# A change to a kernel

A Trainium2 kernel in Tile. Each change is traced through the code before it is run; then its result is given, and at the end why.

## The inputs

From the reference program:

~~~python
D_MODEL = 2048
BATCH = 1
SEQ = 256
DEPTH = 1
EPS = 1e-6
ROPE_THETA = 10000.0
Q_BLOCK = 128
MLA_HEADS = 8
MLA_Q_RANK = 768
MLA_KV_RANK = 512
MLA_NOPE = 128
MLA_ROPE = 64
MLA_V = 128
MLA_QK = MLA_NOPE + MLA_ROPE
DIFF_HEADS = 8
DIFF_HD = 64
DIFF_VD = 2 * DIFF_HD
PEER_HEADS = 8
PEER_NKEYS = 128
PEER_EXPERTS = PEER_NKEYS * PEER_NKEYS
PEER_QDIM = 256
PEER_HALF = PEER_QDIM // 2
PEER_TOPK = 16
PEER_CHUNK = 128
OFF_CQ = 0
OFF_CKV = OFF_CQ + MLA_Q_RANK
OFF_KR = OFF_CKV + MLA_KV_RANK
OFF_DQ = OFF_KR + MLA_ROPE
OFF_DK = OFF_DQ + DIFF_HEADS * 2 * DIFF_HD
OFF_DV = OFF_DK + DIFF_HEADS * 2 * DIFF_HD
OFF_GATE = OFF_DV + DIFF_HEADS * DIFF_VD
IN_COLS = OFF_GATE + 2 * D_MODEL
DEPTH_2 = 2
RET_HEADS = 4
RET_HEAD_DIM = D_MODEL // 2 // RET_HEADS
RET_WIDTH = RET_HEADS * RET_HEAD_DIM
CONV_WIDTH = D_MODEL - RET_WIDTH
CONV_K = 3
RET_CHUNK = 128
EVEN_IN = 4 * RET_WIDTH + 4 * CONV_WIDTH
ATTN_HEAD_DIM = 64
ATTN_Q_HEADS = D_MODEL // ATTN_HEAD_DIM
WINDOW = 128
def setup_inputs(seed=0):
    out = dict(first_inputs(seed))
    for name, value in second_inputs(seed + 1).items():
        if name != "x":
            out[name + "_2"] = value
    return out
def setup_inputs(seed=0):
    import zlib
    import numpy as np
    out = dict(_drawn_inputs(seed))
    spreads = {}
    factors = {'b_gate': 4.206,
     'g_cq': 5.305,
     'g_ckv': 3.95,
     'od_norm_w_2': 8.0,
     'od_q_norm_w_2': 8.0,
     'od_k_norm_w_2': 8.0,
     'od_sinks_2': 56.242}
    for name, (base, spread) in spreads.items():
        noise = np.random.default_rng([zlib.crc32(name.encode()), seed]).standard_normal(out[name].shape)
        drawn = base * np.exp(spread * noise) if base else spread * noise
        out[name] = __import__('jax').numpy.asarray(drawn.astype(out[name].dtype))
    for name, factor in factors.items():
        out[name] = (out[name] * factor).astype(out[name].dtype)
    return out
~~~

## The kernel

This version passes the check below. Parts that the changes do not touch are left out, as marked.

~~~python
import math
from collections import deque
from contextlib import ExitStack
import numpy as np
import concourse.bacc as bacc
import concourse.bass as bass
import concourse.tile as tile
from concourse import mybir
from concourse.bass_utils import run_bass_kernel_spmd
from concourse.masks import make_identity
F32 = mybir.dt.float32
F32R = mybir.dt.float32r
F16 = mybir.dt.float16
U32 = mybir.dt.uint32
AF = mybir.ActivationFunctionType
ALU = mybir.AluOpType
AX = mybir.AxisListType
PSUM = bass.MemoryType.PSUM
P = 128
T = 256
D = 2048
EPS = 1e-6
NEG = -1e30
LAMBDA_INIT = 0.8 - 0.6 * math.exp(-0.3 * 0)
GAINS = [("g_norm1", 16), ("g_cq", 6), ("g_ckv", 4), ("g_norm2", 16), ("g_final", 16),
         ("ev_norm", 16), ("od_norm", 16), ("g_subln", 1)]
GOFF = {}
_o = 0
for _n, _k in GAINS:
    GOFF[_n] = _o
    _o += _k
NGAIN = _o
LOOK = 3
VPE = 1024
class Builder:
    def __init__(self, tc, d, ctx):
        self.tc, self.nc, self.d, self.ctx = tc, tc.nc, d, ctx
        pool = lambda name, bufs, **kw: ctx.enter_context(tc.tile_pool(name=name, bufs=bufs, **kw))
        self.cst = pool("cst", 1)
        self.sl = pool("sl", 1)
        self.rawp = pool("rawp", 4)
        self.hip = pool("hip", 4)
        self.lop = pool("lop", 4)
        self.evp = pool("evp", 6)
        self.smp = pool("smp", 4)
        self.accp = pool("accp", 4, space=PSUM)
        self.trp = pool("trp", 2, space=PSUM)
        self.sdp = pool("sdp", 2, space=PSUM)
        self.queue = deque()
        self.hook = None
        self.tasks = []
        self.credit = 0.0
        self.now = 0
        self.seq = 0
        self.plan = []
        self.ready = {}
        self.nprep = 0
        self.ncons = 0
    def slot(self, tag, shape, dt=F32, name=None):
        return self.sl.tile(shape, dt, tag=tag, name=name or tag)
    def pair(self, tag, dt, name):
        t = self.slot(tag, [P, 32, T], dt, name=name)
        return t[:, 0:16], t[:, 16:32]
    def ev(self, shape=(P, 512), dt=F32):
        return self.evp.tile(list(shape), dt, tag="ev", name="ev")
    def at(self, shape=(P, 512), dt=F32):
        return self.atp.tile(list(shape), dt, tag="at", name="at")
    def acc(self):
        return self.accp.tile([P, 512], F32, tag="acc", name="acc")
    def tr(self):
        return self.trp.tile([P, 512], F32, tag="tr", name="tr")
    def sd(self):
        return self.sdp.tile([P, 512], F32, tag="sd", name="sd")
    def small(self, n, tag, dt=F32, bufs=None):
        return self.smp.tile([P, n], dt, tag=tag, name=tag, **({"bufs": bufs} if bufs else {}))
    def add_plan(self, w):
        nb, kc, _, kk, n = w.shape
        step = 2 if n <= 512 else 1
        for b in range(nb):
            for c in range(kc):
                for k0 in range(0, kk, step):
                    self.plan.append((w[b, c][:, k0:min(kk, k0 + step)], min(step, kk - k0), n))
    def prep(self, upto):
        nc = self.nc
        while self.nprep < min(upto, len(self.plan)):
            src, ks, n = self.plan[self.nprep]
            raw = self.rawp.tile([P, ks, n], F32, tag="raw", name="raw")
            nc.sync.dma_start(raw, src)
            hi = self.hip.tile([P, ks, n], F32R, tag="hi", name="hi")
            lo = self.lop.tile([P, ks, n], F32R, tag="lo", name="lo")
            nc.scalar.activation(hi, raw, AF.Copy)
            nc.vector.tensor_tensor(lo, raw, hi.bitcast(F32), op=ALU.subtract)
            self.ready[self.nprep] = [(hi[:, k], lo[:, k]) for k in range(ks)]
            self.nprep += 1
    def next_part(self):
        self.prep(self.ncons + 1 + LOOK)
        parts = self.ready.pop(self.ncons)
        self.ncons += 1
        return parts
    def spawn(self, gen, label=""):
        if gen is None:
            return
        self.seq += 1
        self.advance([gen, 0, self.seq, label, True], new=True)
    def later(self, fn, label=""):
        self.seq += 1
        self.queue.append((fn, self.seq, label))
    def advance(self, task, new=False):
        try:
            wait = next(task[0])
            task[1] = self.now + (wait or 1)
            if new:
                self.tasks.append(task)
        except StopIteration:
            if not new:
                self.tasks.remove(task)
    def tick(self, rate=0.0):
        self.now += 1
        for task in list(self.tasks):
            if task[1] <= self.now:
                self.advance(task)
        self.credit = min(self.credit + rate, 2.0)
        while self.credit >= 1.0 and self.queue:
            fn, seq, label = self.queue[0]
            if any(t[2] < seq and t[4] for t in self.tasks):
                break
            self.credit -= 1.0
            self.queue.popleft()
            self.advance([fn(), 0, seq, label, False], new=True)
    def settle(self):
        while any(t[4] for t in self.tasks):
            self.tick()
    def flush(self, label=None):
        busy = lambda: (any(label is None or t[3] == label for t in self.tasks)
                        or any(label is None or l == label for _, _, l in self.queue))
        while busy():
            self.tick(1.0)
    def dense(self, w, lhs, evac, rate=0.5):
        nc = self.nc
        nb, kc, _, kk, n = w.shape
        for b in range(nb):
            accs = [self.acc() for _ in range(2)]
            k = 0
            while k < kc * kk:
                if b == 0 and k >= (kc - 1) * kk:
                    self.settle()
                for wh, wl in self.next_part():
                    for t in range(2):
                        xh, xl = lhs(k, t)
                        o = accs[t][:, :n]
                        nc.tensor.matmul(o, xh, wh, start=(k == 0), stop=False)
                        nc.tensor.matmul(o, xh, wl, start=False, stop=False)
                        nc.tensor.matmul(o, xl, wh, start=False, stop=(k == kc * kk - 1))
                    k += 1
                self.tick(rate)
                if self.hook:
                    self.hook()
            for t in range(2):
                self.spawn(evac(b, t, accs[t][:, :n]))
# ... lines 160 to 173 left out
    def transpose4(self, row, n=4):
        ps = self.tr()
        for j in range(n):
            self.nc.tensor.transpose(ps[:, j * P:(j + 1) * P], row[:, j * P:(j + 1) * P], self.ident)
        return ps.rearrange("p (k t) -> p k t", t=P)[:, :n]
    def split_evac(self, ps, hi, lo, gain=None, scale=1.0, row_gain=None):
        nc = self.nc
        n = ps.shape[1]
# ... lines 182 to 192 left out
    def row_to_lhs(self, row, HI, LO, kt, t, n=4, gain=None, scale=1.0):
        ps = self.transpose4(row, n)
        s = slice(t * P, (t + 1) * P)
        self.split_evac(ps, HI[:, kt:kt + n, s], LO[:, kt:kt + n, s],
                        None if gain is None else gain[:, kt:kt + n], scale)
    def rope(self, u, H, half, cos, sin, out):
        nc = self.nc
        w = H * 2 * half
        v = lambda a: a.rearrange("p (h s d) -> p h s d", s=2, d=half)
        m1, m2 = self.at([P, w]), self.at([P, w])
        cb = cos.unsqueeze(1).to_broadcast([P, 2 * H, half])
        sb = sin.unsqueeze(1).to_broadcast([P, 2 * H, half])
        f = lambda a: a.rearrange("p (h d) -> p h d", d=half)
        nc.vector.tensor_tensor(f(m1), f(u), cb, op=ALU.mult)
        nc.vector.tensor_tensor(f(m2), f(u), sb, op=ALU.mult)
        self.rope_combine(m1, m2, half, out)
    def rope_combine(self, m1, m2, half, out):
        nc = self.nc
        v = lambda a: a.rearrange("p (h s d) -> p h s d", s=2, d=half)
        a, b = v(m1), v(m2)
        nc.vector.tensor_tensor(out[:, :, 0], a[:, :, 0], b[:, :, 1], op=ALU.subtract)
        nc.vector.tensor_tensor(out[:, :, 1], a[:, :, 1], b[:, :, 0], op=ALU.add)
    def softmax_bank(self, ps, nh, W, mask, scale, sink=None):
# ... lines 216 to 235 left out
        if sink is not None:
            es = self.small(nh, "sm_es")
            nc.vector.tensor_tensor(es, sink, nm, op=ALU.add)
            nc.scalar.activation(es, es, AF.Exp)
            nc.vector.tensor_tensor(sm, sm, es, op=ALU.add)
        rr = self.small(nh, "sm_r")
        nc.vector.reciprocal(rr, sm)
        return s, rr
    def p_transposed(self, p, n=4):
        flat = p.rearrange("p h w -> p (h w)")
        ps = self.tr()
        for j in range(n):
            self.nc.tensor.transpose(ps[:, j * P:(j + 1) * P], flat[:, j * P:(j + 1) * P], self.ident)
        pT = self.at([P, n, P])
        self.nc.scalar.activation(pT, ps.rearrange("p (k t) -> p k t", t=P)[:, :n], AF.Copy)
        return pT
    def load(self, tile_, src):
        self.nc.gpsimd.dma_start(tile_, src)
    def cload(self, name, shape, dt=F32, pool=None):
        t = (pool or self.cst).tile(shape, dt, tag=name, name=name)
        self.load(t, self.d[name])
        return t
    def bload(self, name, n, pool=None):
        t = (pool or self.cst).tile([P, n], F32, tag=name, name=name)
        self.load(t, self.d[name].to_broadcast([P, n]))
        return t
    def build(self):
        nc, d = self.nc, self.d
        for w in ("w_ckvq", "w_kr", "w_ukv", "w_uq", "w_dqkv", "w_gate", "w_oa", "w_out1", "w_qp"):
            if w == "w_oa":
                wa, wb = d["w_oa"], d["w_ob"]
                for b in range(4):
                    for ww in (wa, wb):
                        self.add_plan(ww[b:b + 1])
            else:
                self.add_plan(d[w])
        for w in ("ev_in", "ev_out", "od_in", "od_out"):
            self.add_plan(d[w])
        cst = self.cst
        self.mhalf = cst.tile([P, 8], F32, tag="mhalf", name="mhalf")
        nc.gpsimd.memset(self.mhalf, -0.5)
        self.ident = cst.tile([P, P], F32, tag="ident", name="ident")
        make_identity(nc, self.ident)
        wz = cst.tile([P, 512], F16, tag="wz", name="wz")
        nc.vector.memset(wz, 0.0)
        wp = self.sd()
        for _ in range(14):
            nc.tensor.matmul(wp, wz[:, :P], wz, start=True, stop=True)
        self.block1()
        self.peer()
        self.even()
        self.odd()
    def stat_sum(self, ss4, tag):
        out = self.cst.tile([P, 2], F32, tag=tag + "_ss", name=tag + "_ss")
        self.nc.vector.tensor_reduce(out, ss4, axis=AX.X, op=ALU.add)
        return out
    def block1(self):
        nc, d, cst = self.nc, self.d, self.cst
        ph = ExitStack()
        ppool = ph.enter_context(self.tc.tile_pool(name="ph1", bufs=1))
        self.atp = ph.enter_context(self.tc.tile_pool(name="at1", bufs=8))
        gains = cst.tile([P, NGAIN], F32, tag="gains", name="gains")
        nc.sync.dma_start(gains, d["gains"])
        G = lambda n: gains[:, GOFF[n]:GOFF[n] + dict(GAINS)[n]]
        self.G = G
        h1 = self.pair("A", F32R, "h1")
        h1h, h1l = h1
        xt_all = self.slot("B", [P, 16, T], name="xt")
# ... lines 304 to 313 left out
        ss1 = cst.tile([P, 2], F32, tag="ss1", name="ss1")
        xr = self.slot("D", [P, 2, D])
        nc.sync.dma_start(xr, d["x"])
        junk = self.slot("G", [P, 2, D], name="junk")
        for t in range(2):
            nc.scalar.activation(junk[:, t], xr[:, t], AF.Square, accum_out=ss1[:, t:t + 1])
        r1 = cst.tile([P, 2], F32, tag="r1", name="r1")
# ... lines 321 to 327 left out
        lq = ppool.tile([P, 4, 64], F32, tag="lq", name="lq")
        self.load(lq.rearrange("p a b -> p (a b)"), d["lambda_qk"].to_broadcast([P, 256]))
        lp = ppool.tile([P, 2, 64], F32, tag="lp", name="lp")
        lqv = lq.rearrange("p (a b) c -> p a b c", b=2)
        nc.vector.tensor_tensor(lp, lqv[:, :, 0], lqv[:, :, 1], op=ALU.mult)
        ls = ppool.tile([P, 2], F32, tag="ls", name="ls")
        nc.vector.tensor_reduce(ls, lp, axis=AX.X, op=ALU.add)
        nc.scalar.activation(ls, ls, AF.Exp)
        nlam = ppool.tile([P, 1], F32, tag="nlam", name="nlam")
# ... lines 337 to 341 left out
        cgain = cst.tile([P, 10], F32, tag="cgain", name="cgain")
        nc.vector.tensor_copy(cgain[:, 0:4], G("g_ckv"))
        nc.vector.tensor_copy(cgain[:, 4:10], G("g_cq"))
        ssl = cst.tile([P, 2, 3], F32, tag="ssl", name="ssl")
        rkv = cst.tile([P, 2], F32, tag="rkv", name="rkv")
        rq = cst.tile([P, 2], F32, tag="rq", name="rq")
# ... lines 348 to 351 left out
        def ev_lat(b, t, ps):
            row = self.ev()
            nc.scalar.activation(row, ps, AF.Copy, scale=r1[:, t:t + 1])
            j = self.ev()
            nc.scalar.activation(j, row, AF.Square, accum_out=ssl[:, t, b:b + 1])
            yield 2
            self.row_to_lhs(row, clh, cll, 4 * b, t, 4, cgain)
# ... lines 359 to 375 left out
        sq = cst.tile([P, 2], F32, tag="sq", name="sq")
        nc.vector.tensor_tensor(sq, ssl[:, :, 1], ssl[:, :, 2], op=ALU.add)
        self.rsqrt(rq, sq, 2, 768)
        def to_T(row, dst, n, t):
            tp = self.transpose4(row, n)
            nc.vector.tensor_copy(dst[:, :, t * P:(t + 1) * P], tp)
        def ev_ukv(b, t, ps):
            if b < 2:
                row = self.ev()
                nc.scalar.activation(row, ps, AF.Copy, scale=rkv[:, t:t + 1])
                yield 2
                to_T(row, knT[:, 4 * b:4 * b + 4], 4, t)
            else:
                nc.scalar.activation(vM[:, t, (b - 2) * 512:(b - 1) * 512], ps, AF.Copy, scale=rkv[:, t:t + 1])
        def ev_uq(b, t, ps):
            row = self.ev()
            nc.scalar.activation(row, ps, AF.Copy, scale=rq[:, t:t + 1])
            if b < 2:
                yield 2
                to_T(row, qnT[:, 4 * b:4 * b + 4], 4, t)
            else:
                rr = self.ev()
                self.rope(row, 8, 32, cos64[:, t], sin64[:, t],
                          rr.rearrange("p (h s d) -> p h s d", h=8, s=2))
                yield 2
                to_T(rr, qrT, 4, t)
# ... lines 402 to 405 left out
        def mla_unit(t, h0, nh):
            W = P * (t + 1)
# ... lines 408 to 435 left out
        dv = ppool.tile([P, 2, 1024], F32, tag="dv", name="dv")
        def ev_dqkv(b, t, ps):
            if b < 4:
                row = self.ev()
                nc.scalar.activation(row, ps, AF.Copy, scale=r1[:, t:t + 1])
                rr = self.ev()
                self.rope(row, 8, 32, cos64[:, t], sin64[:, t],
                          rr.rearrange("p (h s d) -> p h s d", h=8, s=2))
                yield 2
                to_T(rr, dqk[:, 4 * b:4 * b + 4], 4, t)
            else:
                nc.scalar.activation(dv[:, t, (b - 4) * 512:(b - 3) * 512], ps, AF.Copy, scale=r1[:, t:t + 1])
# ... lines 448 to 452 left out
        def diff_unit(t, h0, nh, first, last):
            W = P * (t + 1)
# ... lines 455 to 503 left out
        def ev_gate(b, t, ps):
            if t == 0:
                bg = ppool.tile([P, 512], F32, tag="bg", name="bg")
                self.load(bg, d["b_gate"][:, b * 512:(b + 1) * 512].to_broadcast([P, 512]))
                bgs[0] = bg
            dst = (ga if b < 4 else gb)[:, t, (b % 4) * 512:(b % 4 + 1) * 512]
            nc.vector.scalar_tensor_tensor(dst, ps, r1[:, t:t + 1], bgs[0], op0=ALU.mult, op1=ALU.add)
            nc.scalar.activation(dst, dst, AF.Tanh, scale=0.5)
# ... lines 512 to 514 left out
        oT = lambda o: (lambda k, t: (oTh[:, o + k, t * P:(t + 1) * P], oTl[:, o + k, t * P:(t + 1) * P]))
        xres = self.slot("D", [P, 2, D], name="xres")
        self.xres = xres
        self.load(xres, d["x"])
        for b in range(4):
            sl = slice(b * 512, (b + 1) * 512)
            def ev_a(_, t, ps, sl=sl):
                nc.vector.scalar_tensor_tensor(ga[:, t, sl], ga[:, t, sl], 1.0, ps, op0=ALU.add, op1=ALU.mult)
            def ev_b(_, t, ps, sl=sl, b=b):
                nc.vector.scalar_tensor_tensor(gb[:, t, sl], gb[:, t, sl], 1.0, ps, op0=ALU.add, op1=ALU.mult)
                nc.vector.tensor_tensor(ga[:, t, sl], ga[:, t, sl], gb[:, t, sl], op=ALU.add)
                yield 2
                self.row_to_lhs(ga[:, t, sl], mTh, mTl, 4 * b, t, 4, scale=0.5)
            self.dense(d["w_oa"][b:b + 1], oT(0), ev_a)
            self.dense(d["w_ob"][b:b + 1], oT(8), ev_b)
        h2h, h2l = self.pair("B", F32R, "h2")
        ss2 = cst.tile([P, 2, 4], F32, tag="ss2", name="ss2")
        def ev_out(b, t, ps):
            sl = slice(b * 512, (b + 1) * 512)
            nc.vector.tensor_tensor(xres[:, t, sl], ps, xres[:, t, sl], op=ALU.add)
            j = self.ev()
            nc.scalar.activation(j, xres[:, t, sl], AF.Square, accum_out=ss2[:, t, b:b + 1])
            yield 2
            self.row_to_lhs(xres[:, t, sl], h2h, h2l, 4 * b, t, 4, G("g_norm2"))
        mT = lambda k, t: (mTh[:, k, t * P:(t + 1) * P], mTl[:, k, t * P:(t + 1) * P])
        self.dense(d["w_out1"], mT, ev_out)
        self.h2 = lambda k, t: (h2h[:, k, t * P:(t + 1) * P], h2l[:, k, t * P:(t + 1) * P])
        s2 = self.stat_sum(ss2, "r2")
        self.r2 = cst.tile([P, 2], F32, tag="r2", name="r2")
        self.rsqrt(self.r2, s2, 2, D)
        ph.close()
    def peer(self):
        nc, d, cst = self.nc, self.d, self.cst
        ph = ExitStack()
        pp = ph.enter_context(self.tc.tile_pool(name="ph2", bufs=1))
        self.atp = ph.enter_context(self.tc.tile_pool(name="at2", bufs=3))
        dgp = ph.enter_context(self.tc.tile_pool(name="dgp", bufs=4))
        r2, xres = self.r2, self.xres
        sk = self.cload("skT", [P, 2, P], pool=pp)
        io = pp.tile([P, 16], F32, tag="io", name="io")
        nc.gpsimd.iota(io, [[1, 16]], base=0, channel_multiplier=0, allow_small_or_imprecise_dtypes=True)
        eidx = pp.tile([P, 2, P], U32, tag="eidx", name="eidx")
        gate = pp.tile([P, 2, P], F32, tag="gate", name="gate")
        dots = pp.tile([P, 2, P], F32, tag="dots", name="dots")
        wsl = pp.tile([P, 2, P], F32, tag="wsl", name="wsl")
        sc1 = pp.tile([P, 4, 512], F32, tag="sc1", name="sc1")
        hj = self.slot("A", [P, 8, D // 2], name="hj")
        hrow = hj[:, 0:4].rearrange("p (t a) c -> p t (a c)", t=2)
        gbc = hj[:, 4:6].rearrange("p a c -> p (a c)")
        junk = hj[:, 6].bitcast(F16)
        eq = hj[:, 7]
        nc.sync.dma_start(gbc, d["g_norm2"].to_broadcast([P, D]))
        for t in range(2):
            nc.vector.scalar_tensor_tensor(hrow[:, t], xres[:, t], r2[:, t:t + 1], gbc, op0=ALU.mult, op1=ALU.mult)
        gslot = self.slot("G", [P, 4, D], name="gslot")
        base = [gslot[:, i] for i in range(4)] + [gbc]
        free = deque(base)
        ready = [[0, 0], [0, 0]]
        def top16(vals, v, ix, tmp):
            nc.vector.max(v[:, 0:8], vals)
            nc.vector.max_index(ix[:, 0:8], v[:, 0:8], vals)
            nc.vector.match_replace(tmp, v[:, 0:8], vals, -3.0e38)
            nc.vector.max(v[:, 8:16], tmp)
            nc.vector.max_index(ix[:, 8:16], v[:, 8:16], tmp)
        def rt(n, tag, dt=F32):
            return pp.tile([P, n], dt, tag=tag, name=tag, bufs=2)
        def route(b, t, sc):
            sl = slice(32 * b, 32 * b + 32)
            V = rt(64, "rt_v").rearrange("p (h w s) -> p h w s", h=2, w=2)
            I = rt(64, "rt_i", U32).rearrange("p (h w s) -> p h w s", h=2, w=2)
            for j in range(4):
                tmp = self.at([P, P])
                top16(sc[:, j * P:(j + 1) * P], V[:, j // 2, j % 2], I[:, j // 2, j % 2], tmp)
                yield 1
            tab = rt(64, "rt_tab").rearrange("p (h w s) -> p h w s", h=2, w=2)
            nc.vector.tensor_copy(tab, I)
            nc.vector.tensor_scalar(tab[:, :, 0], tab[:, :, 0], float(P), None, op0=ALU.mult)
            cand = self.at([P, 2, 16, 16])
            nc.vector.tensor_tensor(cand, V[:, :, 0].unsqueeze(3).to_broadcast([P, 2, 16, 16]),
                                    V[:, :, 1].unsqueeze(2).to_broadcast([P, 2, 16, 16]), op=ALU.add)
            cs = rt(32, "rt_cs")
            ci = rt(32, "rt_ci", U32)
            for i in range(2):
                tmp = self.at([P, 256])
                s = slice(i * 16, (i + 1) * 16)
                top16(cand[:, i].rearrange("p a b -> p (a b)"), cs[:, s], ci[:, s], tmp)
                yield 1
            ab = rt(64, "rt_ab", U32).rearrange("p (k w) -> p k w", w=2)
            nc.vector.tensor_single_scalar(ab[:, :, 0], ci, 4, op=ALU.logical_shift_right)
            nc.vector.tensor_single_scalar(ab[:, :, 1], ci, 15, op=ALU.bitwise_and)
            f = rt(64, "rt_f").rearrange("p (k w) -> p k w", w=2)
            nc.vector.tensor_copy(f, ab)
            q = eq.rearrange("p (k w a) -> p k w a", w=2, a=16)
            nc.vector.tensor_tensor(q.rearrange("p k w a -> p (k w) a"),
                                    f.rearrange("p k w -> p (k w)").unsqueeze(2).to_broadcast([P, 64, 16]),
                                    io.unsqueeze(1).to_broadcast([P, 64, 16]), op=ALU.is_equal)
            yield 1
            q4 = eq.rearrange("p (h s a) -> p h s a", h=2, s=16)
            nc.vector.tensor_tensor(q4, q4, tab.rearrange("p h w s -> p h (w s)").unsqueeze(2).to_broadcast([P, 2, 16, 32]),
                                    op=ALU.mult)
            e = rt(32, "rt_e")
            nc.vector.tensor_reduce(e, eq.rearrange("p (k a) -> p k a", a=32), axis=AX.X, op=ALU.add)
            nc.vector.tensor_copy(eidx[:, t, sl], e)
            ready[t][0] = 32 * b + 32
            yield 1
            gv = gate[:, t, sl].rearrange("p (h s) -> p h s", s=16)
            c = cs.rearrange("p (h s) -> p h s", s=16)
            nc.vector.tensor_tensor(gv, c, c[:, :, 0:1].to_broadcast([P, 2, 16]), op=ALU.subtract)
            nc.scalar.activation(gate[:, t, sl], gate[:, t, sl], AF.Exp)
            s2 = self.small(2, "s2")
            nc.vector.tensor_reduce(s2, gv, axis=AX.X, op=ALU.add)
            nc.vector.reciprocal(s2, s2)
            nc.vector.tensor_tensor(gv, gv, s2.unsqueeze(2).to_broadcast([P, 2, 16]), op=ALU.mult)
            ready[t][1] = 32 * b + 32
        def ev_qp(b, t, ps):
            row = self.ev()
            nc.scalar.activation(row, ps, AF.Copy, scale=r2[:, t:t + 1])
            yield 1 + t
            tp = self.transpose4(row)
            qT = self.at([P, 4, P])
            nc.scalar.activation(qT, tp, AF.Copy)
            yield 1
            ps = self.sd()
            for j in range(4):
                nc.tensor.matmul(ps[:, j * P:(j + 1) * P], qT[:, j], sk[:, j % 2], start=True, stop=True)
            if t == 0:
                yield from route(b, t, ps)
            else:
                nc.scalar.activation(sc1[:, b], ps, AF.Copy)
        ss3 = cst.tile([P, 2, 4], F32, tag="ss3", name="ss3")
        fgain = cst.tile([P, 16], F32, tag="fgain", name="fgain")
        nc.vector.tensor_tensor(fgain, self.G("g_final"), self.G("ev_norm"), op=ALU.mult)
        self.h3 = []
        def after_v(b, t):
            h3 = self.h3[0]
            sl = slice(b * 512, (b + 1) * 512)
            j = self.ev()
            nc.scalar.activation(j, xres[:, t, sl], AF.Square, accum_out=ss3[:, t, b:b + 1])
            yield 2
            self.row_to_lhs(xres[:, t, sl], h3[:, t, 0], h3[:, t, 1], 4 * b, 0, 4, fgain)
        def gather(table, t, k):
            g = free.popleft()
            nc.gpsimd.indirect_dma_start(
                out=g, out_offset=None, in_=d[table],
                in_offset=bass.IndirectOffsetOnAxis(ap=eidx[:, t, k:k + 1], axis=0))
            return g
        todo = [(t, k) for t in range(2) for k in range(P)]
        st = {"issue": 0, "dot": 0, "acc": None, "prev": None}
        held = {}
        def can(i):
            return i < len(todo) and todo[i][1] < ready[todo[i][0]][0]
        def fill():
            while free and can(st["issue"] // 2):
                i, which = st["issue"] // 2, st["issue"] % 2
                held[i, which] = gather(("expert_u", "expert_v")[which], *todo[i])
                st["issue"] += 1
        def vsum(i, g):
            t, k = todo[i]
            w = wsl[:, t, k:k + 1]
            if k == 0:
                st["acc"] = [self.acc() for _ in range(2)]
            dg = dgp.tile([P, P], F32, tag="dg", name="dg")
            nc.scalar.activation(dg, self.ident, AF.Copy, scale=w)
            for n in range(2):
                nc.tensor.matmul(st["acc"][n], dg, g[:, n * 512:(n + 1) * 512], start=(k == 0), stop=(k == P - 1))
            nc.vector.scalar_tensor_tensor(xres[:, t, VPE:], g[:, VPE:], w, xres[:, t, VPE:], op0=ALU.mult, op1=ALU.add)
            free.append(g)
            if k == P - 1:
                if t == 0:
                    self.h3.append(self.slot("B", [P, 2, 2, 16, P], F32R, name="h3"))
                for n in range(2):
                    c = slice(n * 512, (n + 1) * 512)
                    nc.vector.tensor_tensor(xres[:, t, c], st["acc"][n], xres[:, t, c], op=ALU.add)
                for b in range(4):
                    self.spawn(after_v(b, t))
        def step():
            fill()
            i = st["dot"]
            if (i, 0) not in held:
                return
            t, k = todo[i]
            if k >= ready[t][1]:
                return
            gu = held.pop((i, 0))
            o = slice(k, k + 1)
            nc.vector.tensor_tensor_reduce(junk, gu, hrow[:, t], 1.0, 0.0, op0=ALU.mult, op1=ALU.add,
                                           accum_out=dots[:, t, o])
            nc.scalar.activation(wsl[:, t, o], dots[:, t, o], AF.Gelu_apprx_tanh)
            nc.scalar.activation(wsl[:, t, o], wsl[:, t, o], AF.Copy, scale=gate[:, t, o])
            free.append(gu)
            st["dot"] += 1
            if st["prev"] is not None:
                vsum(st["prev"], held.pop((st["prev"], 1)))
            st["prev"] = i
            fill()
        n = [0]
        def hook():
            n[0] += 1
            if n[0] % 2 == 0:
                step()
        self.hook = hook
        self.dense(d["w_qp"], self.h2, ev_qp, rate=0.0)
        self.hook = None
        late = [(b, 1) for b in range(4)]
        while st["dot"] < len(todo):
            if late and st["dot"] >= 20 and not any(x[3] == "late" for x in self.tasks) and ready[0][1] == P:
                b, t = late.pop(0)
                self.spawn(route(b, t, sc1[:, b]), "late")
            self.tick()
            step()
            if st["dot"] == len(todo) - 12:
                self.prep(self.ncons + 1 + LOOK)
        vsum(st["prev"], held.pop((st["prev"], 1)))
        self.flush()
        s3 = self.stat_sum(ss3, "r3")
        self.r3 = cst.tile([P, 2], F32, tag="r3", name="r3")
        self.rsqrt(self.r3, s3, 2, D)
        ph.close()
    def even(self):
        nc, d, cst = self.nc, self.d, self.cst
        ph = ExitStack()
        pp = ph.enter_context(self.tc.tile_pool(name="ph3", bufs=1))
        self.atp = ph.enter_context(self.tc.tile_pool(name="at3", bufs=5))
        xres = self.xres
        h3t = self.h3[0]
        gfj = self.slot("A", [P, 3, D], name="gfj")
        gf, junk = gfj[:, 0], gfj[:, 1:3]
        self.load(gf, d["g_final"].to_broadcast([P, D]))
        ssy = cst.tile([P, 2], F32, tag="ssy", name="ssy")
        for t in range(2):
            nc.vector.scalar_tensor_tensor(xres[:, t], xres[:, t], self.r3[:, t:t + 1], gf, op0=ALU.mult, op1=ALU.mult)
            nc.scalar.activation(junk[:, t], xres[:, t], AF.Square, accum_out=ssy[:, t:t + 1])
        ry = cst.tile([P, 2], F32, tag="ry", name="ry")
        rr = cst.tile([P, 2], F32, tag="rr", name="rr")
        rh = cst.tile([P, 2], F32, tag="rh", name="rh")
        self.rsqrt(ry, ssy, 2, D)
        nc.vector.tensor_tensor(rr, ry, self.r3, op=ALU.mult)
        nc.vector.tensor_scalar(rh, rr, 0.5, None, op0=ALU.mult)
        cos = self.cload("cos256", [P, 2, P], pool=pp)
        sin = self.cload("sin256", [P, 2, P], pool=pp)
        decT = self.cload("decT", [P, 4, P], pool=pp)
        qdec = self.cload("qdec", [P, 4, P], pool=pp)
        kdec = self.cload("kdec", [P, 4], pool=pp)
        cw = self.cload("convw", [P, 8, 3], pool=pp)
        qkv = self.slot("G", [P, 32, T], name="qkv")
        qT, kT = qkv[:, 0:8], qkv[:, 8:16]
        vs = qkv[:, 16:32].rearrange("p (a b) t -> p a (b t)", a=4)
        vr, sg = vs[:, 0:2], vs[:, 2:4]
        kd = pp.tile([P, 1024], F32, tag="kd", name="kd")
        zT = pp.tile([P, 4, T + 2], F32, tag="zT", name="zT")
# ... lines 765 to 767 left out
        def silu2(ps, t):
            th = self.ev()
            nc.scalar.activation(th, ps, AF.Tanh, scale=rh[:, t:t + 1])
            nc.vector.tensor_scalar(th, th, 1.0, None, op0=ALU.add)
            return th
# ... lines 773 to 823 left out
        def ev_in(b, t, ps):
# ... lines 825 to 848 left out
            else:
# ... lines 850 to 854 left out
                elif kind == 1:
# ... lines 856 to 860 left out
                    c = pp.tile([P, 4, P], F32, tag="cv", name="cv", bufs=2)
# ... lines 862 to 888 left out
        ss4 = cst.tile([P, 2, 4], F32, tag="ss4", name="ss4")
        def ev_out(b, t, ps):
            sl = slice(b * 512, (b + 1) * 512)
            nc.vector.tensor_tensor(xres[:, t, sl], ps, xres[:, t, sl], op=ALU.add)
            j = self.ev()
            nc.scalar.activation(j, xres[:, t, sl], AF.Square, accum_out=ss4[:, t, b:b + 1])
            yield 2
            self.row_to_lhs(xres[:, t, sl], h4h, h4l, 4 * b, t, 4, self.G("od_norm"))
# ... lines 897 to 900 left out
        self.r4 = cst.tile([P, 2], F32, tag="r4", name="r4")
        self.rsqrt(self.r4, s4, 2, D)
        ph.close()
    def odd(self):
        nc, d, cst = self.nc, self.d, self.cst
        ph = ExitStack()
        pp = ph.enter_context(self.tc.tile_pool(name="ph4", bufs=1))
        self.atp = ph.enter_context(self.tc.tile_pool(name="at4", bufs=9))
        xres, r4 = self.xres, self.r4
        rh = cst.tile([P, 2], F32, tag="rh4", name="rh4")
# ... lines 911 to 913 left out
        for n in ("q", "k"):
            w = self.bload(n + "_norm", 64, pool=pp)
            tb = pp.tile([P, 2, 2, 2, 32], F32, tag=n + "tab", name=n + "tab")
# ... lines 917 to 924 left out
        kT = pp.tile([P, 4, T], F32, tag="kTo", name="kTo")
        vo = pp.tile([P, 2, 256], F32, tag="vo", name="vo")
        masks = self.masks
        maskO = {0: masks[:, 1], 1: masks[:, 2:4].rearrange("p a b -> p (a b)")}
        qrs = pp.tile([P, 2, 32], F32, tag="qrs", name="qrs")
# ... lines 930 to 947 left out
        def att_unit(g, t, h0, nh):
            W = P * (t + 1)
# ... lines 950 to 1012 left out
        def ev_out(b, t, ps):
            sl = slice(b * 512, (b + 1) * 512)
            o = self.ev()
            nc.vector.tensor_tensor(o, ps, xres[:, t, sl], op=ALU.add)
            nc.sync.dma_start(d["out_0_dram"][t * P:(t + 1) * P, sl], o)
        oT = lambda k, t: (oh[:, k, t * P:(t + 1) * P], ol[:, k, t * P:(t + 1) * P])
        self.dense(d["od_out"], oT, ev_out)
        ph.close()
def pack(w, n=512, kk=4):
    k, m = w.shape
    kc = k // (P * kk)
    return np.ascontiguousarray(w.reshape(kc, kk, P, m // n, n).transpose(3, 0, 2, 1, 4))
def chan(a):
    return np.ascontiguousarray(a.reshape(-1, P).T)
def consts():
    f = np.float32
    out = {}
    pos = np.arange(T, dtype=f)
    for d, key in ((64, "64"), (256, "256")):
        inv = (f(10000.0) ** (-np.arange(0, d, 2, dtype=f) / f(d))).astype(f)
        ang = (pos[:, None] * inv[None, :]).astype(f)
        lay = lambda a: np.ascontiguousarray(a.astype(f).reshape(2, P, d // 2).transpose(1, 0, 2))
        out["cos" + key] = lay(np.cos(ang))
        out["sin" + key] = lay(np.sin(ang))
# ... lines 1037 to 1040 left out
    lg = np.log(1.0 - 2.0 ** (-5.0 - np.arange(4)))
    diff = (i[None, :] - i[:, None]).astype(np.float64)
    dec = np.where(diff[:, None, :] >= 0, np.exp(lg[None, :, None] * np.maximum(diff[:, None, :], 0)), 0.0)
    out["decT"] = np.ascontiguousarray((dec / 16.0).astype(f))
    out["qdec"] = np.ascontiguousarray(np.broadcast_to(np.exp(lg[:, None] * (i[None, :] + 1.0)), (P, 4, P)).astype(f))
    out["kdec"] = np.ascontiguousarray((np.exp(lg[None, :] * (127.0 - i[:, None])) / 16.0).astype(f))
    return out
def arrange(a):
    a = {k: np.asarray(v) for k, v in a.items()}
    x = a["x"][0]
    o = {}
    o["xT"] = np.ascontiguousarray(x.T.reshape(16, P, T).transpose(1, 0, 2))
    o["x"] = np.ascontiguousarray(x.reshape(2, P, D).transpose(1, 0, 2))
    o["gains"] = np.concatenate([chan(a["g_norm1"][0]), chan(a["g_cq"][0]), chan(a["g_ckv"][0]), chan(a["g_norm2"][0]),
                                 chan(a["g_final"]), chan(a["ev_norm_w_2"][0]), chan(a["od_norm_w_2"][0]),
                                 chan(a["g_subln"][0])], axis=1)
    w = a["w_in"][0]
    cq, ckv, kr, rest = 768, 512, 64, 1344
    o["w_ckvq"] = pack(np.concatenate([w[:, cq:cq + ckv], w[:, :512]], 1))
    o["w_kr"] = pack(np.concatenate([w[:, 512:768], w[:, 1280:1344]], 1), n=320)
    o["w_dqkv"] = pack(w[:, rest:rest + 3072])
    o["w_gate"] = pack(w[:, rest + 3072:])
    uq = a["w_uq"][0].reshape(768, 8, 192)
    o["w_uq"] = pack(np.concatenate([uq[:, :, :128].reshape(768, 1024), uq[:, :, 128:].reshape(768, 512)], 1), kk=3)
    ukv = a["w_ukv"][0].reshape(512, 8, 256)
    o["w_ukv"] = pack(np.concatenate([ukv[:, :, :128].reshape(512, 1024), ukv[:, :, 128:].reshape(512, 1024)], 1))
    o["w_oa"] = pack(a["w_o_mla"][0])
    o["w_ob"] = pack(a["w_o_diff"][0])
    o["w_out1"] = pack(a["w_out"][0])
    o["w_qp"] = pack(a["w_q_peer"][0])
    o["skT"] = np.ascontiguousarray(a["sub_keys"][0].transpose(2, 0, 1))
    o["expert_u"] = a["expert_u"][0]
    o["expert_v"] = a["expert_v"][0]
    o["g_norm2"] = a["g_norm2"][0][None]
    e = a["ev_w_in_2"][0]
    cols = [np.arange(i * 1024, (i + 1) * 1024) for i in (0, 1, 2, 3)]
    for h in range(2):
        for i in (6, 5, 4, 7):
            cols.append(np.arange(i * 1024 + h * 512, i * 1024 + (h + 1) * 512))
    o["ev_in"] = pack(e[:, np.concatenate(cols)])
    o["ev_out"] = pack(a["ev_w_out_2"][0])
    o["convw"] = np.ascontiguousarray(a["ev_conv_w_2"][0].reshape(3, 8, P).transpose(2, 1, 0))
    e = a["od_w_in_2"][0]
    o["od_in"] = pack(np.concatenate([e[:, 2048:2560], e[:, :2048], e[:, 2560:]], 1))
    o["od_out"] = pack(a["od_w_out_2"][0])
    o["b_gate"] = a["b_gate"][0][None]
    o["lambda_qk"] = a["lambda_qk"][0].reshape(1, 256)
    o["g_final"] = a["g_final"][None]
    o["q_norm"] = a["od_q_norm_w_2"]
    o["k_norm"] = a["od_k_norm_w_2"]
    o["sinks"] = a["od_sinks_2"]
    o.update(consts())
    return {k: np.ascontiguousarray(v) for k, v in o.items()}
def build(ins):
    nc = bacc.Bacc("TRN2", target_bir_lowering=False, num_devices=1)
    d = {n: nc.dram_tensor(n, v.shape, mybir.dt.from_np(v.dtype), kind="ExternalInput").ap() for n, v in ins.items()}
    d["out_0_dram"] = nc.dram_tensor("out_0_dram", [T, D], F32, kind="ExternalOutput").ap()
    with tile.TileContext(nc) as tc, ExitStack() as ctx:
        Builder(tc, d, ctx).build()
    return nc
def kernel(**inputs):
    ins = arrange(inputs)
    nc = build(ins)
    r = run_bass_kernel_spmd(nc, [ins], core_ids=[0])
    return np.asarray(r.results[0]["out_0_dram"]).reshape(1, T, D)
~~~

## The check

Each version is built for the chip and then run in the instruction-level simulator with its race detector on. The run must end, and the outputs must be finite and agree with the reference within bounds. A version can fail by a data race, a semaphore race, a deadlock, NaN or inf, wrong values, a read of memory that it has not written, or a refusal by the build. The simulator fills memory that was never written with NaN and refuses most reads of bytes that still belong to an earlier tile. Tile gives a tile its slot at its first write; tiles of one tag take their slots in the order in which the code first writes them, while other ready work may be reordered; a deadlock over slots is found when the kernel is built. The race detector takes semaphore waits and drains, with what follows from them, as order. Queue order serves between TensorE's matmuls and transposes, except in the row-tile case below; on another engine it does not order a compute instruction's write after an earlier compute instruction's read, whatever the distance. It also counts as data races, when nothing orders them, two engines on one PSUM bank and 32-partition quadrant, reads included; two matmuls from different row tiles of one tiling mode into one bank and quadrant; and two Pool instructions in which different Q7 cores both read or both write the same 16 partitions, the cores being counted from each operand's start partition. A wait on an engine's compute instruction covers its earlier compute instructions. Most reads of SBUF or PSUM bytes last written under another tensor's name are refused, padding included.

## Change 1, to the kernel above

~~~diff
--- before.py
+++ after.py
@@ -31,7 +31,7 @@
     _o += _k
 NGAIN = _o
 LOOK = 3
-VPE = 1024
+VLAG = 36
 class Builder:
     def __init__(self, tc, d, ctx):
         self.tc, self.nc, self.d, self.ctx = tc, tc.nc, d, ctx
@@ -39,8 +39,7 @@
         self.cst = pool("cst", 1)
         self.sl = pool("sl", 1)
         self.rawp = pool("rawp", 4)
-        self.hip = pool("hip", 4)
-        self.lop = pool("lop", 4)
+        self.hlp = pool("hlp", 4)
         self.evp = pool("evp", 6)
         self.smp = pool("smp", 4)
         self.accp = pool("accp", 4, space=PSUM)
@@ -86,8 +85,8 @@
             src, ks, n = self.plan[self.nprep]
             raw = self.rawp.tile([P, ks, n], F32, tag="raw", name="raw")
             nc.sync.dma_start(raw, src)
-            hi = self.hip.tile([P, ks, n], F32R, tag="hi", name="hi")
-            lo = self.lop.tile([P, ks, n], F32R, tag="lo", name="lo")
+            hl = self.hlp.tile([P, 2, ks, n], F32R, tag="hl", name="hl")
+            hi, lo = hl[:, 0], hl[:, 1]
             nc.scalar.activation(hi, raw, AF.Copy)
             nc.vector.tensor_tensor(lo, raw, hi.bitcast(F32), op=ALU.subtract)
             self.ready[self.nprep] = [(hi[:, k], lo[:, k]) for k in range(ks)]
@@ -548,16 +547,18 @@
         ph = ExitStack()
         pp = ph.enter_context(self.tc.tile_pool(name="ph2", bufs=1))
         self.atp = ph.enter_context(self.tc.tile_pool(name="at2", bufs=3))
-        dgp = ph.enter_context(self.tc.tile_pool(name="dgp", bufs=4))
         r2, xres = self.r2, self.xres
         sk = self.cload("skT", [P, 2, P], pool=pp)
+        vmask = self.cload("vmask", [P, 8, 32], pool=pp)
         io = pp.tile([P, 16], F32, tag="io", name="io")
         nc.gpsimd.iota(io, [[1, 16]], base=0, channel_multiplier=0, allow_small_or_imprecise_dtypes=True)
         eidx = pp.tile([P, 2, P], U32, tag="eidx", name="eidx")
+        eidv = pp.tile([P, 2, P], U32, tag="eidv", name="eidv")
         gate = pp.tile([P, 2, P], F32, tag="gate", name="gate")
         dots = pp.tile([P, 2, P], F32, tag="dots", name="dots")
-        wsl = pp.tile([P, 2, P], F32, tag="wsl", name="wsl")
-        sc1 = pp.tile([P, 4, 512], F32, tag="sc1", name="sc1")
+        ef = pp.tile([P, 2, P], F32, tag="ef", name="ef")
+        nc.vector.memset(dots, 0.0)
+        nc.vector.memset(ef, 0.0)
         hj = self.slot("A", [P, 8, D // 2], name="hj")
         hrow = hj[:, 0:4].rearrange("p (t a) c -> p t (a c)", t=2)
         gbc = hj[:, 4:6].rearrange("p a c -> p (a c)")
@@ -567,9 +568,9 @@
         for t in range(2):
             nc.vector.scalar_tensor_tensor(hrow[:, t], xres[:, t], r2[:, t:t + 1], gbc, op0=ALU.mult, op1=ALU.mult)
         gslot = self.slot("G", [P, 4, D], name="gslot")
-        base = [gslot[:, i] for i in range(4)] + [gbc]
-        free = deque(base)
-        ready = [[0, 0], [0, 0]]
+        sc1 = gslot[:, 3].rearrange("p (b c) -> p b c", b=4)
+        free = deque([(gslot[:, i], False) for i in range(3)] + [(gbc, False)])
+        ready = [0, 0]
         def top16(vals, v, ix, tmp):
             nc.vector.max(v[:, 0:8], vals)
             nc.vector.max_index(ix[:, 0:8], v[:, 0:8], vals)
@@ -578,6 +579,12 @@
             nc.vector.max_index(ix[:, 8:16], v[:, 8:16], tmp)
         def rt(n, tag, dt=F32):
             return pp.tile([P, n], dt, tag=tag, name=tag, bufs=2)
+        def spread(dst, src, b, copy):
+            tp = self.tr()
+            nc.tensor.transpose(tp[:, :P], src, self.ident)
+            tv = tp[32 * b:32 * b + 32, :P].rearrange("p (i m) -> p m i", m=4)
+            for m in range(4):
+                copy(dst[32 * m:32 * m + 32], tv[:, m])
         def route(b, t, sc):
             sl = slice(32 * b, 32 * b + 32)
             V = rt(64, "rt_v").rearrange("p (h w s) -> p h w s", h=2, w=2)
@@ -612,20 +619,19 @@
             q4 = eq.rearrange("p (h s a) -> p h s a", h=2, s=16)
             nc.vector.tensor_tensor(q4, q4, tab.rearrange("p h w s -> p h (w s)").unsqueeze(2).to_broadcast([P, 2, 16, 32]),
                                     op=ALU.mult)
-            e = rt(32, "rt_e")
-            nc.vector.tensor_reduce(e, eq.rearrange("p (k a) -> p k a", a=32), axis=AX.X, op=ALU.add)
-            nc.vector.tensor_copy(eidx[:, t, sl], e)
-            ready[t][0] = 32 * b + 32
+            nc.vector.tensor_reduce(ef[:, t, sl], eq.rearrange("p (k a) -> p k a", a=32), axis=AX.X, op=ALU.add)
+            nc.vector.tensor_copy(eidx[:, t, sl], ef[:, t, sl])
             yield 1
             gv = gate[:, t, sl].rearrange("p (h s) -> p h s", s=16)
             c = cs.rearrange("p (h s) -> p h s", s=16)
             nc.vector.tensor_tensor(gv, c, c[:, :, 0:1].to_broadcast([P, 2, 16]), op=ALU.subtract)
             nc.scalar.activation(gate[:, t, sl], gate[:, t, sl], AF.Exp)
+            spread(eidv[:, t, sl], ef[:, t], b, nc.vector.tensor_copy)
             s2 = self.small(2, "s2")
             nc.vector.tensor_reduce(s2, gv, axis=AX.X, op=ALU.add)
             nc.vector.reciprocal(s2, s2)
             nc.vector.tensor_tensor(gv, gv, s2.unsqueeze(2).to_broadcast([P, 2, 16]), op=ALU.mult)
-            ready[t][1] = 32 * b + 32
+            ready[t] = 32 * b + 32
         def ev_qp(b, t, ps):
             row = self.ev()
             nc.scalar.activation(row, ps, AF.Copy, scale=r2[:, t:t + 1])
@@ -652,61 +658,92 @@
             nc.scalar.activation(j, xres[:, t, sl], AF.Square, accum_out=ss3[:, t, b:b + 1])
             yield 2
             self.row_to_lhs(xres[:, t, sl], h3[:, t, 0], h3[:, t, 1], 4 * b, 0, 4, fgain)
-        def gather(table, t, k):
-            g = free.popleft()
-            nc.gpsimd.indirect_dma_start(
-                out=g, out_offset=None, in_=d[table],
-                in_offset=bass.IndirectOffsetOnAxis(ap=eidx[:, t, k:k + 1], axis=0))
-            return g
-        todo = [(t, k) for t in range(2) for k in range(P)]
-        st = {"issue": 0, "dot": 0, "acc": None, "prev": None}
-        held = {}
-        def can(i):
-            return i < len(todo) and todo[i][1] < ready[todo[i][0]][0]
+        seq = []
+        for j in range(256 + VLAG):
+            if j < 256:
+                seq.append(("u", j))
+            if j >= VLAG:
+                seq.append(("v", j - VLAG))
+        st = {"issue": 0, "use": 0, "acc": None, "keep": True, "gone": 0}
+        held, lws, pair = {}, {}, []
+        def vpos(v):
+            t, b, r = v // P, v // 32 % 4, v % 32
+            return t, b, r // 4, r % 4
         def fill():
-            while free and can(st["issue"] // 2):
-                i, which = st["issue"] // 2, st["issue"] % 2
-                held[i, which] = gather(("expert_u", "expert_v")[which], *todo[i])
+            while free and st["issue"] < len(seq):
+                kind, j = seq[st["issue"]]
+                if kind == "u":
+                    t, k = j // P, j % P
+                    if k >= ready[t]:
+                        return
+                    table, ix = "expert_u", eidx[:, t, k:k + 1]
+                else:
+                    t, b, i, q = vpos(j)
+                    c = 32 * b + 8 * q + i
+                    table, ix = "expert_v", eidv[:, t, c:c + 1]
+                g = free.popleft()
+                nc.gpsimd.indirect_dma_start(out=g[0], out_offset=None, in_=d[table],
+                                             in_offset=bass.IndirectOffsetOnAxis(ap=ix, axis=0))
+                held[kind, j] = g
                 st["issue"] += 1
-        def vsum(i, g):
-            t, k = todo[i]
-            w = wsl[:, t, k:k + 1]
-            if k == 0:
-                st["acc"] = [self.acc() for _ in range(2)]
-            dg = dgp.tile([P, P], F32, tag="dg", name="dg")
-            nc.scalar.activation(dg, self.ident, AF.Copy, scale=w)
-            for n in range(2):
-                nc.tensor.matmul(st["acc"][n], dg, g[:, n * 512:(n + 1) * 512], start=(k == 0), stop=(k == P - 1))
-            nc.vector.scalar_tensor_tensor(xres[:, t, VPE:], g[:, VPE:], w, xres[:, t, VPE:], op0=ALU.mult, op1=ALU.add)
-            free.append(g)
-            if k == P - 1:
+        def give(g):
+            if st["keep"] or not g[1]:
+                free.append(g)
+            else:
+                st["gone"] += 1
+        def weights(t, b):
+            sl = slice(32 * b, 32 * b + 32)
+            nc.scalar.activation(dots[:, t, sl], dots[:, t, sl], AF.Gelu_apprx_tanh)
+            nc.vector.tensor_tensor(dots[:, t, sl], dots[:, t, sl], gate[:, t, sl], op=ALU.mult)
+            yield 1
+            wT = self.small(32, "wT", bufs=2)
+            spread(wT, dots[:, t], b, lambda o, i: nc.scalar.activation(o, i, AF.Copy))
+            lw = pp.tile([P, 4, 8, 32], F32, tag="lw", name="lw", bufs=2)
+            nc.vector.tensor_tensor(lw, vmask.unsqueeze(1).to_broadcast([P, 4, 8, 32]),
+                                    wT.rearrange("p (g i) -> p g i", g=4).unsqueeze(3).to_broadcast([P, 4, 8, 32]), op=ALU.mult)
+            lws[t, b] = lw
+        def use_u(j):
+            t, k = j // P, j % P
+            g = held.pop(("u", j))
+            nc.vector.tensor_tensor_reduce(junk, g[0], hrow[:, t], 1.0, 0.0, op0=ALU.mult, op1=ALU.add,
+                                           accum_out=dots[:, t, k:k + 1])
+            give(g)
+            if k % 32 == 31:
+                self.spawn(weights(t, k // 32))
+        def use_v(v):
+            pair.append(v)
+            if len(pair) < 2:
+                return
+            gs = [held.pop(("v", x)) for x in pair]
+            if v % P == 1:
+                st["acc"] = [self.acc() for _ in range(4)]
+            for n in range(4):
+                for x, g in zip(pair, gs):
+                    t, b, i, q = vpos(x)
+                    nc.tensor.matmul(st["acc"][n][32 * q:32 * q + 32], lws[t, b][:, q, i], g[0][:, n * 512:(n + 1) * 512],
+                                     start=(x % P < 4), stop=(x % P >= P - 4))
+            pair.clear()
+            for g in gs:
+                give(g)
+            if v % P == P - 1:
+                t = v // P
                 if t == 0:
                     self.h3.append(self.slot("B", [P, 2, 2, 16, P], F32R, name="h3"))
-                for n in range(2):
+                for n in range(4):
                     c = slice(n * 512, (n + 1) * 512)
                     nc.vector.tensor_tensor(xres[:, t, c], st["acc"][n], xres[:, t, c], op=ALU.add)
-                for b in range(4):
-                    self.spawn(after_v(b, t))
+                    self.spawn(after_v(n, t))
         def step():
             fill()
-            i = st["dot"]
-            if (i, 0) not in held:
-                return
-            t, k = todo[i]
-            if k >= ready[t][1]:
-                return
-            gu = held.pop((i, 0))
-            o = slice(k, k + 1)
-            nc.vector.tensor_tensor_reduce(junk, gu, hrow[:, t], 1.0, 0.0, op0=ALU.mult, op1=ALU.add,
-                                           accum_out=dots[:, t, o])
-            nc.scalar.activation(wsl[:, t, o], dots[:, t, o], AF.Gelu_apprx_tanh)
-            nc.scalar.activation(wsl[:, t, o], wsl[:, t, o], AF.Copy, scale=gate[:, t, o])
-            free.append(gu)
-            st["dot"] += 1
-            if st["prev"] is not None:
-                vsum(st["prev"], held.pop((st["prev"], 1)))
-            st["prev"] = i
-            fill()
+            while st["use"] < len(seq):
+                kind, j = seq[st["use"]]
+                if (kind, j) not in held or (kind == "v" and vpos(j)[:2] not in lws):
+                    return
+                (use_u if kind == "u" else use_v)(j)
+                st["use"] += 1
+                fill()
+                if kind == "v" or j < VLAG:
+                    return
         n = [0]
         def hook():
             n[0] += 1
@@ -715,16 +752,27 @@
         self.hook = hook
         self.dense(d["w_qp"], self.h2, ev_qp, rate=0.0)
         self.hook = None
-        late = [(b, 1) for b in range(4)]
-        while st["dot"] < len(todo):
-            if late and st["dot"] >= 20 and not any(x[3] == "late" for x in self.tasks) and ready[0][1] == P:
-                b, t = late.pop(0)
-                self.spawn(route(b, t, sc1[:, b]), "late")
+        for _ in range(4):
+            free.append((self.hlp.tile([P, D], F32, tag="hl", name="hg"), True))
+        late = [0, 1, 2, 3]
+        while st["use"] < len(seq):
+            if st["use"] >= 20 and ready[0] == P and not any(x[3] == "late" for x in self.tasks):
+                if late:
+                    b = late.pop(0)
+                    self.spawn(route(b, 1, sc1[:, b]), "late")
+                elif ready[1] == P and sc1 is not None:
+                    free.append((gslot[:, 3], False))
+                    sc1 = None
             self.tick()
             step()
-            if st["dot"] == len(todo) - 12:
+            if st["keep"] and st["use"] >= len(seq) - 16:
+                st["keep"] = False
+                for g in [g for g in free if g[1]]:
+                    free.remove(g)
+                    st["gone"] += 1
+            if st["gone"] == 4:
+                st["gone"] = 0
                 self.prep(self.ncons + 1 + LOOK)
-        vsum(st["prev"], held.pop((st["prev"], 1)))
         self.flush()
         s3 = self.stat_sum(ss3, "r3")
         self.r3 = cst.tile([P, 2], F32, tag="r3", name="r3")
@@ -1044,6 +1092,11 @@
     out["decT"] = np.ascontiguousarray((dec / 16.0).astype(f))
     out["qdec"] = np.ascontiguousarray(np.broadcast_to(np.exp(lg[:, None] * (i[None, :] + 1.0)), (P, 4, P)).astype(f))
     out["kdec"] = np.ascontiguousarray((np.exp(lg[None, :] * (127.0 - i[:, None])) / 16.0).astype(f))
+    vm = np.zeros((4, 32, 8, 32), f)
+    for m in range(4):
+        for i_ in range(8):
+            vm[m, :, i_, 4 * i_ + m] = 1.0
+    out["vmask"] = vm.reshape(P, 8, 32)
     return out
 def arrange(a):
     a = {k: np.asarray(v) for k, v in a.items()}
~~~

### Trace

1. Hunks in the diff's order.
   - `VPE` becomes `VLAG = 36`.
   - Pools `hip` and `lop` (4 bufs each) become `hlp`, bufs 4, tag `hl`.
   - `prep` makes one `[P, 2, ks, n]` F32R tile and slices `hi` and `lo` from it.
   - `peer` drops `dgp`, `wsl` and its own `sc1`, and adds `vmask`, `eidv`, `ef` and two memsets. `sc1` becomes a view of `gslot[:, 3]`, and `free` starts with four buffers.
   - `spread` uses tag `tr`. `route` writes `ef`, `eidx` and `eidv`.
   - The gather, `vsum` and `step` code becomes `seq`, `fill`, `weights`, `use_u` and `use_v`, with tag `lw`, tag `wT` and four `acc` banks.
   - After `self.dense(d["w_qp"], ...)`, four `hg` tiles of tag `hl` enter `free`. They leave it before the last `prep`.
   - `consts` adds `vmask`.

2. Space. The `hl` slot is 2·2·512·4 = 8192 bytes, times 4 = 32768; the old pair was 4·4096 + 4·4096 = 32768. An `hg` tile of `[P, 2048]` F32 is 8192 bytes and fits the slot. In peer, removed: wsl 1024 + sc1 8192 + dg 4·512 + rt_e 2·128 = 11520. Added: vmask 1024 + eidv 1024 + ef 1024 + lw 2·4096 + wT 2·128 = 11520. No growth in bytes in `peer`.

3. `spread` indices. After the transpose, partition is slot k and column is token. `tv = tp[32b:32b+32, :P].rearrange("p (i m) -> p m i", m=4)` makes `tv[:, m]` `[32, 32]` over tokens 4i+m. It lands at `dst[32m + kk, i]`, so column c of `eidv` with partition 32m+kk holds expert 32b+kk of token 4(c-32b)+m. In `fill`, `c = 32 * b + 8 * q + i`, hence token 32q+4i+m. `vmask[m, :, i, 4i+m] = 1` sends that partition to output row 4i+m of quadrant q, again token 32q+4i+m. `wT` split as `(g i)` with g=4 picks column 8q+i. The three agree for v=0 (b0,i0,q0), v=5 (i1,q1) and v=127 (b3,i7,q3).

4. Operand legality. `spread` copies PSUM to SBUF on VectorE or ScalarE with one tensor input, starts at multiples of 32. The F32 transpose of `ef[:, t]` reads all 128 columns; are unwritten ones NaN? `nc.vector.memset(ef, 0.0)` and the same for `dots` fill them. `sc1` is a Python name of `peer`, read by `ev_qp` as a closure and set to `None` only once `ready[1] == P`, so no later `sc1[:, b]` is formed.

5. PSUM groups in `use_v`. Outputs are `acc[n][32q:32q+32]`, K=128, M=32: column tiles in one row tile. The Trainium skill's PSUM page states the zero region as the bank times the written quadrants, so `start=(x % P < 4)` opens each quadrant once (v = 0,1,2,3), and 124..127 close them. All matmuls sit on TensorE without a change of row tile. No fault.

6. Could the four `acc` tiles starve `dense`? w_qp has nb=4 and 8 parts per b, so 32 hook calls and 16 `step()` calls, each ending after at most one u because `j < VLAG` returns. At most 16 u are used, and the first v comes after u 36. No v starts inside `dense`.

7. `lw` rotation. Weights for b are made after u 32b+31 and read by v 32b..32b+31, which finish near u 32b+67. The tile two later is written after u 32b+95. Two bufs suffice.

8. The `hl` slots, with part numbers. `next_part` runs `self.prep(self.ncons + 1 + LOOK)` with LOOK = 3. Let N be the last part of w_qp. Consuming N first calls `prep(N + 4)`, so `nprep` is N+4 and parts N+1, N+2, N+3 are already prepared. The plan places `ev_in` directly after `w_qp`, so `min(upto, len(self.plan))` does not cut this off. Those three parts own three `hl` tiles, written by ScalarE and VectorE.

9. Who releases them? Their readers are matmuls of the `ev_in` dense call, which pops `self.ready` in part order; the printed `peer` contains no `next_part` after w_qp. So three of the four `hl` slots stay taken through `peer`. The fourth is the one of part N, free after its matmuls.

10. Now `for _ in range(4): free.append((self.hlp.tile([P, D], F32, tag="hl", name="hg"), True))`. Four tiles ask for slots of the same tag. All four are popped by `fill` and first written by gathers, in order, after the three prepared parts. The first `hg` takes part N's slot. The second `hg` needs another slot: the release of part N+1, or of the first `hg`.

11. Could the first `hg` be released early, so that the second follows it in one slot? The first `hg` is used again and again: `give` returns it to `free` while `st["keep"]` holds, until `st["use"] >= len(seq) - 16`, with len(seq) = 512. Its uses come after uses of the second `hg` in code order. A u use writes `junk`, the same bytes every time, and a v use accumulates into the same `acc` banks, so the later use is ordered behind the earlier one. The first `hg` therefore cannot finish before the second has been gathered and consumed.

12. Could the release of part N+1 come early? Its matmuls take the h3 operand as `lhs`, going by `h3t = self.h3[0]` in `even` (the dense call itself is in left-out lines). That `h3` is written by `after_v`, which reads `xres` after all 128 v of a t are summed. For t=1 these are gathered through `free`, including the second `hg`. So: gather into `hg` 2 → slot of part N+1 → matmuls of ev_in → h3 → sums of v → gather into `hg` 2. The cycle closes, and reordering of ready work does not break it.

13. Does the `gone` logic help? `if st["gone"] == 4: ... self.prep(...)` only delays part N+4 until the four `hg` have retired. It does nothing for N+1 to N+3, which were prepared before. In the earlier version nothing but `prep` used these tags, so three held parts plus one more fitted in four bufs.

14. Remaining places. `seq` gives v j−36 after u j, so `eidv` of that block is written before `fill` indexes it: `ready[t]` is raised after `spread` is issued. Python's own loop ends, since `ready[1]` rises through the `late` routes. `vmask` arrives by `cload` from `consts`, whose new lines are printed. rsqrt, split_evac, ev_in and most of even's dense calls are left out, and none of them can take back parts consumed in code order after `peer`.

15. Weighing. Indices, PSUM groups and space hold. The fault is the slot count of tag `hl`: three prepared parts plus four `hg` tiles on four slots, with the prepared parts freed only by work that needs the `hg` gathers. It does not depend on the schedule and should be found while the kernel is built. The forecast is a deadlock over slots.

Verdict before the run: it deadlocks (chance of passing: 5 in 100).

### Result

The version deadlocked.

~~~text
DeadlockException: Deadlock detected!
Tile gfj_9383 (needed by I-9384, InstDMACopy from kernel.py::252) is waiting for a slot of tag 'A' of pool 'sl' (bufs=1); all of that tag's slots are held by hj_5123.
Tile hg_6020 (needed by I-6038, InstDMACopy from kernel.py::685) is waiting for a slot of tag 'hl' of pool 'hlp' (bufs=4); all of that tag's slots are held by hg_6019, hl_5933, hl_5967, hl_5990.
Tile raw_9486 (needed by I-9487, InstDMACopy from kernel.py::87) is waiting for a slot of tag 'raw' (without tag= or offset=, a tile's tag is its name) of pool 'rawp' (bufs=4); all of that tag's slots are held by raw_9241, raw_9435, raw_9452, raw_9469.
If the tiles on a line above must be live at the same time, raise bufs= for their tag or give some of them another tag.
  line 1156, in kernel: nc = build(ins)
  line 1151, in build: with tile.TileContext(nc) as tc, ExitStack() as ctx:
~~~

## Trying a fix

Steps 8 to 12 found it: hg_6020 needs a fourth-tag slot while hl_5933, hl_5967 and hl_5990, the three prepared ev_in parts, and hg_6019 hold pool hlp. A repair must keep prep inside w_qp's parts until that dense ends; the later prep(...) then supplies ev_in.

~~~diff
--- before.py
+++ after.py
@@ -82,5 +82,5 @@
     def prep(self, upto):
         nc = self.nc
-        while self.nprep < min(upto, len(self.plan)):
+        while self.nprep < min(upto, self.cap):
             src, ks, n = self.plan[self.nprep]
             raw = self.rawp.tile([P, ks, n], F32, tag="raw", name="raw")
@@ -269,4 +269,5 @@
             else:
                 self.add_plan(d[w])
+        self.cap = len(self.plan)
         for w in ("ev_in", "ev_out", "od_in", "od_out"):
             self.add_plan(d[w])
@@ -752,4 +753,5 @@
         self.hook = hook
         self.dense(d["w_qp"], self.h2, ev_qp, rate=0.0)
+        self.cap = len(self.plan)
         self.hook = None
         for _ in range(4):
~~~

With the cap, every hl tile before the hg tiles belongs to w_qp and is freed by its own matmuls, so four slots serve four hg tiles. The prep after gone reaches 4 makes four ev_in parts, which wait only for gathers and uses traced earlier. Space is unchanged. The remaining risk is a second fault in the new PSUM quadrants or copies, which the build's deadlock kept from running. Chance of passing: 82 in 100.

The patched version passed the check.

The run confirms that ending the lookahead at `w_qp` removes the deadlock; the patched version was not run on a chip. The patch cures the fault and gives up preparing three `ev_in` parts before the expert loop.

"fourth-tag slot" is wrong: all four slots of tag `hl` are taken. "must" is too strong: a tag of their own for the `hg` tiles, space allowing, would also do. "belongs to w_qp" omits earlier weights' tiles.

## Why change 1 failed

The rule comes from the message and the check's text: a tile's first write waits for a slot of its tag, and tiles of one tag are first written in code order. A slot that a tile has to wait for must not be freed only by work that needs that tile's data. Before the change the lookahead was the same, but only `prep` used the tags `hi` and `lo`, with four slots each.

On a chip. The build stops while the instructions are being ordered, so no program exists and nothing reaches a chip.

The trace in hindsight. The forecast was right. Steps 8 to 12 decided it: step 10's "The second `hg` needs another slot" is what the message prints.

Recounted: 32 parts in `w_qp`, 16 calls of `step()` inside its `dense`, 11520 bytes removed and added, and 512 entries in `seq` all agree.

Steps 9 and 12 rested on left-out lines for the `ev_in` dense call. The message does not name that call, but the three held `hl` tiles fit it. The pass of the patched version supports steps 2 to 7, on indices, operands, PSUM groups and space, as far as the check reaches.

To carry over. When a change lends a pool tag's slots to a second use, count the tiles that lookahead has already written under that tag and still holds, and ask whether their release depends on the borrower's own work.
